# A change to a kernel

A Trainium2 kernel in Tile for eight cores. Each change is traced through the code before it is run; then its result is given, and at the end why.

## The inputs

From the reference program:

~~~python
D_MODEL = 1024
BATCH = 1
SEQ = 1024
DEPTH = 1
GDN_HEADS = 4
GDN_DK = 128
GDN_DV = 128
GDN_CONV = 4
GDN_CHUNK = 64
HG_HEADS = 4
HG_DF = 128
HG_DI = 128
HG_CHUNK = 16
N_BRANCH = 2
NORM_EPS = 1e-6
GDN_QK = GDN_HEADS * GDN_DK
GDN_V = GDN_HEADS * GDN_DV
HG_F = HG_HEADS * HG_DF
HG_I = HG_HEADS * HG_DI
SPLIT_SIZES = [2 * GDN_QK + GDN_V,
               GDN_HEADS,
               GDN_HEADS,
               GDN_V,
               HG_F,
               HG_F,
               HG_I,
               HG_I,
               N_BRANCH * D_MODEL]
IN_COLS = sum(SPLIT_SIZES)
SPLIT_IDX = [int(v) for v in np.cumsum(SPLIT_SIZES)[:-1]]
kernel_name = "hybrid_gdn_hgrn2_gated_merge"
_drawn_inputs = setup_float32
def setup_float32(seed: int = 0) -> dict:
    key = jax.random.key(0)
    ks = jax.random.split(key, 12)
    f32 = jnp.float32
    x = jax.random.normal(ks[0], (BATCH, SEQ, D_MODEL), f32)
    norm_w = 1.0 + 0.02 * jax.random.normal(ks[1], (DEPTH, D_MODEL), f32)
    w_in = jax.random.normal(ks[2], (DEPTH, D_MODEL, IN_COLS), f32) * D_MODEL ** -0.5
    conv_w = jax.random.normal(ks[3], (DEPTH, GDN_CONV, 2 * GDN_QK + GDN_V), f32) * GDN_CONV ** -0.5
    a_log = jnp.log(jax.random.uniform(ks[4], (DEPTH, GDN_HEADS), f32, 1.0, 16.0))
    dt = jnp.exp(jax.random.uniform(ks[5], (DEPTH, GDN_HEADS), f32, np.log(1e-3), np.log(1e-1)))
    dt_bias = dt + jnp.log(-jnp.expm1(-dt))
    gdn_norm_w = 1.0 + 0.02 * jax.random.normal(ks[6], (DEPTH, GDN_DV), f32)
    hg_lb_logits = 0.1 * jax.random.normal(ks[7], (DEPTH, HG_F), f32)
    hg_norm_w = 1.0 + 0.02 * jax.random.normal(ks[8], (DEPTH, HG_DI), f32)
    w_branch = jax.random.normal(ks[9], (DEPTH, N_BRANCH, GDN_V, D_MODEL), f32) * GDN_V ** -0.5
    w_out = jax.random.normal(ks[10], (DEPTH, D_MODEL, D_MODEL), f32) * D_MODEL ** -0.5
    final_norm_w = 1.0 + 0.02 * jax.random.normal(ks[11], (D_MODEL,), f32)
    return {"x": x, "norm_w": norm_w, "w_in": w_in, "conv_w": conv_w, "a_log": a_log,
            "dt_bias": dt_bias, "gdn_norm_w": gdn_norm_w, "hg_lb_logits": hg_lb_logits,
            "hg_norm_w": hg_norm_w, "w_branch": w_branch, "w_out": w_out,
            "final_norm_w": final_norm_w}
def setup_float32(seed=0):
    import zlib
    import numpy as np
    out = dict(_drawn_inputs(seed))
    spreads = {}
    factors = {'norm_w': 3.095, 'gdn_norm_w': 8.0, 'hg_norm_w': 8.0, 'final_norm_w': 2.827}
    for name, (base, spread) in spreads.items():
        noise = np.random.default_rng([zlib.crc32(name.encode()), seed]).standard_normal(out[name].shape)
        drawn = base * np.exp(spread * noise) if base else spread * noise
        out[name] = __import__('jax').numpy.asarray(drawn.astype(out[name].dtype))
    for name, factor in factors.items():
        out[name] = (out[name] * factor).astype(out[name].dtype)
    return out
def setup_inputs():
    return {k: jnp.asarray(v).astype(jnp.bfloat16) for k, v in setup_float32(0).items()}
~~~

## The kernel

This version passes the check below. Parts that the changes do not touch are left out, as marked.

~~~python
import numpy as np
import ml_dtypes
import concourse.bass as bass
from concourse import mybir
from concourse.replica_groups import PhysicalAddress, crosses_d2d, dma_engine_bitmask_d2d, get_dma_mask_from_physical, logical_to_physical_core_id
AF = mybir.ActivationFunctionType
ALU = mybir.AluOpType
AX = mybir.AxisListType
BF = mybir.dt.bfloat16
F32 = mybir.dt.float32
U16 = mybir.dt.uint16
GROUP = [list(range(8))]
EPS = 1e-6
LEVELS = (1, 2, 4, 8, 16, 32, 64)
def input_shard_spec():
    return {
        "x": (None, "hbm", None),
        "a_log": (None, ("core_a", "core_b")),
        "dt_bias": (None, ("core_a", "core_b")),
    }
def _consts():
    r = np.arange(128)
    j, i = r[:, None], r[None, :]
    ident = (j == i).astype(np.float32)
    U = (j <= i).astype(np.float32)
    SU = (j > i).astype(np.float32)
    LM = []
# ... lines 28 to 42 left out
def kernel(tc, ins, outs):
# ... lines 44 to 52 left out
    with tc.sbuf_pool(name="sb", bufs=1) as sb, tc.psum_pool(name="ps", bufs=1) as pp:
        def after(inst, *deps):
            for d in deps:
                tc.add_manual_dep(inst.ins, d.ins.name, mybir.DependencyInfo(mybir.DependencyClass.NoSync, mybir.DependencyReason.DATA), reason="order")
            return inst
        def tap(name, tag, dt=F32):
            return pp.tile([128, 512 if dt == F32 else 1024], dt, name=name, tag=tag, bufs=2)
        idt = sb.tile([128, 256], BF, name="idt")
# ... lines 61 to 63 left out
        xta = sb.tile([128, 4, 1024], BF, name="xta", tag="xA")
        xt = [xta[:, t, :] for t in range(4)]
        xhl = sb.tile([32, 128], BF, name="xhl")
        nrows = sb.tile([8, 128], BF, name="nrows")
        rows = sb.tile([12, 128], BF, name="rows")
        pc = sb.tile([128, 16], F32, name="pct")
        W12 = sb.tile([128, 8, 392], BF, name="W12", tag="wB")
        W1, W2 = W12[:, :, 8:136], W12[:, :, 136:392]
        WAB = W12[:, :, 0:8]
# ... lines 73 to 82 left out
        alog = sb.tile([128, 1], BF, name="alog")
        dtb = sb.tile([128, 1], BF, name="dtb")
        nc.gpsimd.dma_start(out=alog[:], in_=ins["a_log"][:, :].to_broadcast([128, 1]))
        nc.gpsimd.dma_start(out=dtb[:], in_=ins["dt_bias"][:, :].to_broadcast([128, 1]))
        cf = sb.tile([128, cf_np.shape[1]], F32, name="cft")
        h_s = pid_s // 2
        WCa = sb.tile([128, 5, 8, 128], BF, name="WCa", tag="wA")
        WC = {nm: WCa[:, i, :, :] for i, nm in enumerate("kqvhf")}
        def wload(dst, off):
            nc.sync.dma_start(out=dst, in_=wv[:, :, bass.ds(h_s * 128 + off, 128)])
# ... lines 93 to 98 left out
        evh = sb.tile([32, 8, 128], BF, name="evh", tag="ev1")
# ... lines 100 to 104 left out
        rows2 = sb.tile([2, 128], BF, name="rows2")
# ... lines 106 to 109 left out
        HS = cf[0:32, 512:516]
# ... lines 111 to 113 left out
        cb = sb.tile([128, cb_np.shape[1] - 256], BF, name="cbt")
        nc.sync.dma_start(out=cb[:], in_=cb_d[:, 256:])
        LM = [cb[:, l * 128:128 + l * 128] for l in range(8)]
# ... lines 117 to 120 left out
        WG = sb.tile([128, 8, 2048], BF, name="WG")
        for k in range(8):
            nc.sync.dma_start(out=WG[:, k, :], in_=wv[:, k, 4104:6152])
        WB = sb.tile([128, 8, 1024], BF, name="WB")
# ... lines 125 to 127 left out
        xo = sb.tile([128, 1024], BF, name="xo")
        nc.sync.dma_start(out=xo[:], in_=x[bass.ds(h_s * 128, 128), :])
        fnw = sb.tile([128, 1024], BF, name="fnw")
        nc.sync.dma_start(out=fnw[:], in_=ins["final_norm_w"][:].rearrange("(o d) -> o d", o=1).to_broadcast([128, 1024]))
        WOh = []
        for k in range(2):
            WOh.append(sb.tile([128, 4, 1024], BF, name=f"WO{k}", tag="w" + "AB"[k]))
            nc.sync.dma_start(out=WOh[k][:],
                              in_=ins["w_out"][0].rearrange("(k p) e -> p k e", p=128)[:, k * 4:k * 4 + 4, :])
        mhalf = sb.tile([128, 16], F32, name="mhalf")
        nc.gpsimd.memset(mhalf[:, 0:8], -0.5)
        nc.gpsimd.memset(mhalf[:, 8:16], 0.5)
        zb = sb.tile([128, 128], BF, name="zb")
        nc.vector.memset(zb[:], 0.0)
        wz = sb.tile([128, 512], BF, name="wz")
        nc.vector.memset(wz[:], 0.0)
        send = sb.tile([128, 2, 4, 2, 128], BF, name="send")
        nc.vector.memset(send[:], 0.0)
        ssx = sb.tile([128, 8], F32, name="ssx")
        nc.vector.memset(ssx[:], 1.0)
        epst = sb.tile([128, 1], F32, name="epst")
        nc.vector.memset(epst[:], EPS)
        oneb = sb.tile([128, 1], BF, name="oneb")
        nc.vector.memset(oneb[:], 1.0)
        junk = sb.tile([128, 512], BF, name="junk")
        pid_i = nc.vector.memset(junk[:, bass.ds(pid_v // 2, 1)], 0.0)
        def rsqrt(dst, src, n, scale, eps):
            tmp = sb.tile([128, 16], F32, name=f"rs{n}_{dst.tensor.name}")
            nc.gpsimd.tensor_scalar(out=tmp[:, 0:n], in0=src, scalar1=scale, scalar2=eps, op0=ALU.mult, op1=ALU.add)
            nc.gpsimd.tensor_tensor(out=dst, in0=tmp[:, 0:n], in1=mhalf[:, 0:n], op=ALU.pow)
        xnT = sb.tile([128, 8, 516], BF, name="xnT")
        scr = sb.tile([128, 2, 1024], BF, name="scr", tag="xB")
        nw = sb.tile([128, 8], F32, name="nw")
        lnx = sb.tile([128, 8], F32, name="lnx")
        rsx = sb.tile([128, 8], F32, name="rsx")
# ... lines 163 to 167 left out
        for t in range(4):
# ... lines 169 to 172 left out
            if t == 3:
                rpw = tap("rpw", "g", BF)
                nc.tensor.transpose(rpw[:, 0:12], rows[:], ident[0:12, 0:12])
                rw = sb.tile([128, 12], F32, name="rw")
# ... lines 177 to 196 left out
        dg = sb.tile([128, 12, 128], BF, name="dg")
# ... lines 198 to 205 left out
        ssh = sb.tile([32, 1], F32, name="ssh")
        sh_i = nc.vector.scalar_tensor_tensor(out=scr[0:32, 1, 0:128], in0=xh, scalar=1.0, in1=xh, op0=ALU.mult, op1=ALU.mult, accum_out=ssh[:])
        rrow = sb.tile([128, 516], F32, name="rrow")
# ... lines 209 to 214 left out
        hi = sb.tile([128, 4, 128], BF, name="hi")
        hqT = sb.tile([128, 512], BF, name="hqT")
        zz = sb.tile([128, 4, 256], BF, name="zz")
        SEG = {"q": 0, "k": 1, "v": 2}
        def proj_c(nm):
            pm = tap(f"pm{nm}", "h")
            ph = tap(f"ph{nm}", "f")
            for k in range(8):
                pc_m[nm, k] = nc.tensor.matmul(pm[:], lhsT=WC[nm][:, k, :], rhs=xnT[:, k, 4:516], start=(k == 0), stop=(k == 7))
            for k in range(8):
                nc.tensor.matmul(ph[:, 0:4], lhsT=WC[nm][:, k, :], rhs=xnT[:, k, 0:4], start=(k == 0), stop=(k == 7))
            pcs = sb.tile([128, 516], BF, name=f"pc{nm}", tag="pcs", bufs=3)
            after(nc.vector.tensor_tensor(out=pcs[:, 0:4], in0=ph[:, 0:4], in1=rrow[:, 0:4], op=ALU.mult), vz_i)
            pi_ = nc.vector.tensor_tensor(out=pcs[:, 4:516], in0=pm[:], in1=rrow[:, 4:516], op=ALU.mult)
            after(pi_, vz_i)
            pcs_[nm] = pcs
        cv_m, pc_m = {}, {}
        def conv(nm):
            cv = tap(f"cv{nm}", "f")
            for tp_ in range(4):
                m_ = nc.tensor.matmul(cv[:], lhsT=dg[:, tp_ * 3 + SEG[nm], :], rhs=pcs_[nm][:, 1 + tp_:513 + tp_], start=(tp_ == 0), stop=(tp_ == 3))
                if tp_ == 0:
                    cv_first[nm] = m_
                cv_m[nm, tp_] = m_
            chT[nm] = sb.tile([128, 512], BF, name=f"{nm}T")
            return after(nc.scalar.activation(out=chT[nm][:], in_=cv[:], func=AF.Silu), pre18)
        pm = tap("pmk", "h")
        for lo in (0, 128, 256, 384):
            for k in range(8):
                m_ = nc.tensor.matmul(pm[:, lo:lo + 128], lhsT=WC["k"][:, k, :], rhs=xnT[:, k, 4 + lo:132 + lo], start=(k == 0), stop=(k == 7))
                if lo == 384 and k == 0:
                    after(m_, pka_i, hp_i)
                if lo == 384 and k == 4:
                    for t in range(4):
                        prr_i = after(nc.tensor.transpose(prr[:, t * 128:(t + 1) * 128], rsx[:, t:t + 1].to_broadcast([128, 128]), IDf), m_)
                    prh = tap("prh", "g")
                    prh_i = after(nc.tensor.matmul(prh[:, 0:4], lhsT=ssh[:].to_broadcast([32, 128]), rhs=HS, start=True, stop=True), prr_i)
                if lo == 384 and k == 5:
                    after(m_, prh_i)
            pka_i = m_
        rr_i = nc.vector.tensor_copy(rrow[:, 4:516], prr[:])
        after(nc.scalar.activation(out=lnx[:, 4:8], in_=prh[:, 0:4], func=AF.Ln, scale=1.0 / 1024, bias=epst[:]), rsx_i)
# ... lines 257 to 261 left out
        pcs = sb.tile([128, 516], BF, name="pck", tag="pcs", bufs=3)
        pcs_["k"] = pcs
        pck_i = nc.vector.tensor_tensor(out=pcs[:, 4:516], in0=pm[:], in1=rrow[:, 4:516], op=ALU.mult)
        after(nc.vector.tensor_tensor(out=pcs[:, 0:4], in0=ph[:, 0:4], in1=rrow[:, 0:4], op=ALU.mult), pck_i)
        ab2 = sb.tile([128, 4, 2], F32, name="ab2")
# ... lines 267 to 269 left out
        ua = sb.tile([128, 4], F32, name="ua")
        nc.vector.tensor_scalar(out=ua[:], in0=ab2[:, :, 0], scalar1=dtb[:], scalar2=None, op0=ALU.add)
        na = sb.tile([128, 4], F32, name="na")
        nc.vector.scalar_tensor_tensor(out=na[:], in0=ua[:], scalar=-1.0, in1=ua[:], op0=ALU.mult, op1=ALU.min)
        ea = sb.tile([128, 1], F32, name="ea")
        ea_i = after(nc.scalar.activation(out=ea[:], in_=alog[:], func=AF.Exp), rsx_i)
        e4 = sb.tile([128, 4], F32, name="e4")
        nc.scalar.activation(out=e4[:], in_=na[:], func=AF.Exp)
        l4 = sb.tile([128, 4], F32, name="l4")
        l4_i = nc.scalar.activation(out=l4[:], in_=e4[:], func=AF.Ln, bias=1.0)
        bb = sb.tile([128, 4], F32, name="bb")
        nc.vector.tensor_scalar(out=bb[:], in0=ab2[:, :, 1], scalar1=-1.0, scalar2=80.0, op0=ALU.mult, op1=ALU.min)
        be = sb.tile([128, 4], F32, name="be")
        be_i = nc.scalar.activation(out=be[:], in_=bb[:], func=AF.Exp)
        pre0 = after(nc.scalar.preload_act_table_set("exp_and_others"), l4_i, be_i, ea_i, rsh_i)
        nbe = sb.tile([128, 4], F32, name="nbe")
        nc.vector.tensor_scalar(out=nbe[:], in0=be[:], scalar1=-1.0, scalar2=-1.0, op0=ALU.mult, op1=ALU.add)
        sp = sb.tile([128, 4], F32, name="sp")
        nc.vector.scalar_tensor_tensor(out=sp[:], in0=ua[:], scalar=0.0, in1=l4[:], op0=ALU.max, op1=ALU.add)
        g = sb.tile([128, 4], F32, name="g")
# ... lines 290 to 292 left out
        gs = sb.tile([128, 4, 128], F32, name="gs", tag="f5", bufs=4)
# ... lines 294 to 301 left out
        thk = sb.tile([128, 512], BF, name="thk", tag="f5", bufs=4)
        thk_i = after(nc.scalar.activation(out=thk[:], in_=cvk[:], func=AF.Tanh, scale=0.5), pre0)
        kT = sb.tile([128, 512], BF, name="kT")
        kT_i = nc.vector.scalar_tensor_tensor(out=kT[:], in0=thk[:], scalar=1.0, in1=cvk[:], op0=ALU.add, op1=ALU.mult)
        E = sb.tile([128, 4, 128], BF, name="E")
# ... lines 307 to 311 left out
        sq = sb.tile([128, 2, 512], BF, name="sq", tag="f5", bufs=4)
        sq_i = nc.vector.tensor_tensor(out=sq[:, 0, :], in0=kT[:], in1=kT[:], op=ALU.mult)
        pss = tap("pss", "g")
        for t in range(4):
            pss_last = nc.tensor.matmul(pss[:, t:t + 1], lhsT=sq[:, 0, t * 128:(t + 1) * 128], rhs=oneb[:], start=True, stop=True)
        pss_i = pss_last
        pg = tap("pg", "i")
        pg0_i = after(nc.tensor.matmul(pg[:, 0:4], lhsT=Uf, rhs=g[:], start=True, stop=True), pss_last)
        pg1_i = nc.tensor.matmul(pg[:, 4:8], lhsT=SUf, rhs=g[:], start=True, stop=True)
        pg_i = nc.tensor.matmul(pg[:, 8:12], lhsT=ONEf, rhs=g[:], start=True, stop=True)
        eg = sb.tile([128, 12], F32, name="eg")
        eg_i = after(nc.scalar.activation(out=eg[:], in_=pg[:, 0:12], func=AF.Exp), pre0)
        pre18 = after(nc.scalar.preload_act_table_set("silu_and_others"), E_i, thk_i, eg_i)
        ss = sb.tile([128, 8], F32, name="ss")
        ccd = sb.tile([128, 4], F32, name="ccd")
        nc.vector.scalar_tensor_tensor(out=ccd[:], in0=pss[:, 0:4], scalar=4.0 * EPS, in1=nbe[:], op0=ALU.add, op1=ALU.mult)
        ncc = sb.tile([128, 4], F32, name="ncc")
        ncc_i = nc.vector.reciprocal(ncc[:], ccd[:])
        cc = sb.tile([128, 4], F32, name="cc")
        N = sb.tile([128, 4, 128], BF, name="N")
        VZ = sb.tile([128, 4, 2, 128], BF, name="VZ")
        V0 = sb.tile([128, 4, 128], BF, name="V0")
        m4 = lambda m: m.unsqueeze(1).to_broadcast([128, 4, 128])
        m2 = lambda m: m.unsqueeze(1).to_broadcast([128, 2, 128])
        NL = [None] + [sb.tile([128, 4, 128], BF, name=f"NL{l}") for l in range(1, 7)]
        X1 = sb.tile([128, 4, 128], BF, name="X1")
        p24 = []
        for hh in range(2):
            p2 = tap(f"p2_{hh}", "i")
            p24.append(p2[:].rearrange("p (t g c) -> p t g c", t=2, g=2))
        for hh in range(2):
            hs = slice(2 * hh, 2 * hh + 2)
            for t in (2 * hh, 2 * hh + 1):
                n_i = nc.vector.scalar_tensor_tensor(out=N[:, t, :], in0=pKK[:, t * 128:(t + 1) * 128], scalar=ncc[:, t:t + 1], in1=E[:, t, :], op0=ALU.mult, op1=ALU.mult)
            nc.vector.tensor_tensor(out=V0[:, hs, :], in0=N[:, hs, :], in1=m2(LM[0]), op=ALU.mult)
            vz_i = nc.vector.tensor_tensor(out=V0[:, hs, :], in0=V0[:, hs, :], in1=m2(ident), op=ALU.add)
            if hh == 0:
                vz0_i = vz_i
            else:
                n3_i = n_i
            first = None
            for t2 in range(2):
                m_ = nc.tensor.matmul(p24[hh][:, t2, 1, :], lhsT=V0[:, 2 * hh + t2, :], rhs=ident, start=(first is None), stop=False, skip_group_check=True)
                if first is None:
                    first = m_
                else:
                    after(m_, first)
            z0_i = nc.scalar.activation(out=VZ[:, hs, 1, :], in_=p24[hh][:, :, 1, :], func=AF.Copy)
            if hh == 0:
                p20_i = m_
            else:
                p21_i = m_
            nc.vector.tensor_tensor(out=NL[1][:, hs, :], in0=N[:, hs, :], in1=m2(LM[1]), op=ALU.mult)
        after(nc.vector.tensor_scalar(out=ss[:, 0:4], in0=pss[:, 0:4], scalar1=4.0 * EPS, scalar2=None, op0=ALU.add), vz_i)
        after(nc.vector.tensor_scalar(out=cc[:], in0=ncc[:], scalar1=-1.0, scalar2=None, op0=ALU.mult), vz_i)
        vs = [None] * 7
        p1m = {}
        for l in range(1, 7):
            if l == 1:
                nc.vector.tensor_tensor(out=NL[2][:], in0=N[:], in1=m4(LM[2]), op=ALU.mult)
                nc.vector.tensor_tensor(out=NL[3][:], in0=N[:], in1=m4(LM[3]), op=ALU.mult)
            elif l < 5:
                after(nc.vector.tensor_tensor(out=NL[l + 2][:], in0=N[:], in1=m4(LM[l + 2]), op=ALU.mult), vs[l - 1])
            Vl = lambda t: V0[:, t, :] if l == 1 else VZ[:, t, 0, :]
            for hh in range(2):
                hs = slice(2 * hh, 2 * hh + 2)
                p1 = tap(f"p1_{l}{hh}", "g")
                for t2 in range(2):
                    t = 2 * hh + t2
                    p1m[l, hh, t2] = after(nc.tensor.matmul(p1[:, t2 * 128:(t2 + 1) * 128], lhsT=NL[l][:, t, :], rhs=VZ[:, t, 1, :], start=True, stop=True), p21_i)
                nc.scalar.activation(out=X1[:, hs, :], in_=p1[:, 0:256].rearrange("p (t c) -> p t c", t=2), func=AF.Copy)
                for t2 in range(2):
                    t = 2 * hh + t2
                    if l < 6:
                        nc.tensor.matmul(p24[hh][:, t2, 1, :], lhsT=Vl(t), rhs=X1[:, t, :], start=False, stop=False, skip_group_check=True)
                for t2 in range(2):
                    t = 2 * hh + t2
                    lastmm = nc.tensor.matmul(p24[hh][:, t2, 0, :], lhsT=X1[:, t, :], rhs=Vl(t), start=False, stop=(l == 6 and t2 == 1), skip_group_check=True)
                if l < 6:
                    nc.scalar.activation(out=VZ[:, hs, 1, :], in_=p24[hh][:, :, 1, :], func=AF.Copy)
                vs[l] = nc.vector.tensor_tensor(out=VZ[:, hs, 0, :], in0=p24[hh][:, :, 0, :], in1=V0[:, hs, :], op=ALU.add)
        V = VZ[:, :, 0, :]
        vlast = lastmm
        phf = tap("phf", "h")
        for k in range(8):
            m_ = nc.tensor.matmul(phf[:], lhsT=WC["f"][:, k, :], rhs=xnT[:, k, 4:516], start=(k == 0), stop=(k == 7))
            after(m_, pka_i if k < 4 else pE_i if k == 4 else pg0_i)
            if k == 5:
                after(pg1_i, m_)
            elif k == 6:
                after(m_, pg1_i)
                after(pg_i, m_)
            elif k == 7:
                after(m_, pg_i)
        fx = sb.tile([128, 512], F32, name="fx", tag="f5", bufs=4)
        fx_i = after(nc.vector.tensor_tensor(out=fx[:], in0=phf[:], in1=rrow[:, 4:516], op=ALU.mult), vz0_i)
        after(n3_i, fx_i)
        th = sb.tile([128, 512], F32, name="th", tag="f5", bufs=4)
        after(nc.scalar.activation(out=th[:], in_=fx[:], func=AF.Tanh, scale=0.5), pre18, z0_i)
        PP = sb.tile([128, 512], F32, name="PP")
        after(nc.vector.tensor_scalar(out=PP[:], in0=th[:], scalar1=0.5, scalar2=0.5, op0=ALU.mult, op1=ALU.add), vz_i)
        khT = sb.tile([128, 512], BF, name="khT")
        after(nc.scalar.activation(out=khT[:], in_=th[:], func=AF.Copy, scale=-0.5, bias=0.5), z0_i)
        pq = tap("phq", "h")
        for k in range(8):
            after(nc.tensor.matmul(pq[:], lhsT=WC["h"][:, k, :], rhs=xnT[:, k, 4:516], start=(k == 0), stop=(k == 7)), pss_i)
        after(nc.vector.tensor_tensor(out=hqT[:], in0=pq[:], in1=rrow[:, 4:516], op=ALU.mult), vz_i)
        pn = tap("pn", "h")
        for t in range(4):
            for k in range(8):
                after(nc.tensor.matmul(pn[:, t * 128:(t + 1) * 128], lhsT=xnT[:, k, 4 + t * 128:132 + t * 128], rhs=W1[:, k, :], start=(k == 0), stop=(k == 7)), p21_i)
            nc.scalar.activation(out=hi[:, t, :], in_=pn[:, t * 128:(t + 1) * 128], func=AF.Copy, scale=rsx[:, t:t + 1])
        rpn = tap("rpn", "f", BF)
        nc.tensor.transpose(rpn[:, 0:2], rows2[:], ident[0:2, 0:2])
        rw2 = sb.tile([128, 2], F32, name="rw2")
        nc.vector.tensor_copy(rw2[:], rpn[:, 0:2])
        skd = sb.tile([128, 4], F32, name="skd")
        nc.vector.tensor_tensor(out=skd[:], in0=cc[:], in1=eg[:, 4:8], op=ALU.mult)
        pkn = tap("pkn", "f", BF)
        for t in range(4):
            nc.tensor.transpose(pkn[:, t * 128:(t + 1) * 128], kT[:, t * 128:(t + 1) * 128], ident)
        neg_ = sb.tile([128, 4], F32, name="neg_")
        nc.gpsimd.tensor_scalar(out=neg_[:], in0=eg[:, 0:4], scalar1=-1.0, scalar2=None, op0=ALU.mult)
        dgl = sb.tile([128, 4, 128], BF, name="dgl")
        for t in range(4):
            nc.gpsimd.tensor_scalar(out=dgl[:, t, :], in0=ident, scalar1=eg[:, 8 + t:9 + t], scalar2=None, op0=ALU.mult)
        R = sb.tile([128, 4, 256], BF, name="R")
        kd = sb.tile([128, 4, 128], BF, name="kd")
        for t in range(4):
            nc.scalar.activation(out=R[:, t, 128:256], in_=pkn[:, t * 128:(t + 1) * 128], func=AF.Copy, scale=neg_[:, t:t + 1])
            nc.scalar.activation(out=kd[:, t, :], in_=pkn[:, t * 128:(t + 1) * 128], func=AF.Copy, scale=skd[:, t:t + 1])
        proj_c("v")
        after(p1m[2, 0, 0], pc_m["v", 1])
        conv("v")
        vT = chT["v"]
        svr = sb.tile([128, 4], F32, name="svr")
        svr_i = nc.gpsimd.tensor_tensor(out=svr[:], in0=ss[:, 0:4], in1=mhalf[:, 8:12], op=ALU.pow)
        pvn = tap("pvn", "f", BF)
        for t in range(4):
            nc.tensor.transpose(pvn[:, t * 128:(t + 1) * 128], vT[:, t * 128:(t + 1) * 128], ident)
        for t in range(4):
            nc.scalar.activation(out=R[:, t, 0:128], in_=pvn[:, t * 128:(t + 1) * 128], func=AF.Copy, scale=svr[:, t:t + 1])
        zz_i, zm = [], {}
        def zproj(t, tag, pz=None):
            lo = 0 if pz is None else 256
            if pz is None:
                pz = tap(f"pz{t}", tag)
            for k in range(8):
                m_ = nc.tensor.matmul(pz[:, lo:lo + 256], lhsT=xnT[:, k, 4 + t * 128:132 + t * 128], rhs=W2[:, k, :], start=(k == 0), stop=(k == 7))
                if k in (0, 4):
                    zm[t, k] = m_
            if t != 2:
                for t_ in ((2, 3) if t == 3 else (t,)):
                    o = 256 if t_ == 3 else 0
                    zz_i.append(nc.scalar.activation(out=zz[:, t_, :], in_=pz[:, o:o + 256], func=AF.Copy, scale=rsx[:, t_:t_ + 1]))
            return pz
        zproj(0, "f")
        proj_c("q")
        qT_i = conv("q")
        qT = chT["q"]
        nc.scalar.activation(out=sq[:, 1, :], in_=qT[:], func=AF.Square)
        psq = tap("psq", "f")
        for t in range(4):
            nc.tensor.matmul(psq[:, t:t + 1], lhsT=sq[:, 1, t * 128:(t + 1) * 128], rhs=oneb[:], start=True, stop=True)
        nc.vector.tensor_scalar(out=ss[:, 4:8], in0=psq[:, 0:4], scalar1=EPS, scalar2=None, op0=ALU.add)
        pKQ = tap("pKQ", "f")
        for t in range(4):
            s_ = slice(t * 128, (t + 1) * 128)
            kq_i = nc.tensor.matmul(pKQ[:, s_], lhsT=kT[:, s_], rhs=qT[:, s_], start=True, stop=True)
            if t == 0:
                kq0_i = kq_i
        Eu = sb.tile([128, 4, 128], BF, name="Eu")
        Eu_i = nc.gpsimd.tensor_tensor(out=Eu[:], in0=E[:], in1=m4(UPb), op=ALU.mult)
        aq = sb.tile([128, 4, 128], BF, name="aq")
        for t in range(4):
            s_ = slice(t * 128, (t + 1) * 128)
            nc.vector.scalar_tensor_tensor(out=aq[:, t, :], in0=pKQ[:, s_], scalar=cc[:, t:t + 1], in1=Eu[:, t, :], op0=ALU.mult, op1=ALU.mult)
        egb = sb.tile([128, 4], BF, name="egb")
        nc.gpsimd.tensor_copy(egb[:], eg[:, 0:4])
        pGr = tap("pGr", "f", BF)
        for t in range(4):
            nc.tensor.transpose(pGr[:, t * 128:(t + 1) * 128], egb[:, t:t + 1].to_broadcast([128, 128]), ident)
        qeG = sb.tile([128, 512], BF, name="qeG")
        nc.vector.tensor_tensor(out=qeG[:], in0=pGr[:, 0:512], in1=qT[:], op=ALU.mult)
        UW = sb.tile([128, 4, 256], BF, name="UW")
        for hf_ in range(2):
            pu = tap(f"pu{hf_}", "g")
            for t2 in range(2):
                t = hf_ * 2 + t2
                nc.tensor.matmul(pu[:, t2 * 256:(t2 + 1) * 256], lhsT=V[:, t, :], rhs=R[:, t, :], start=True, stop=True)
            dst = UW[:, hf_ * 2:hf_ * 2 + 2, :]
            src = pu[:].rearrange("p (t c) -> p t c", t=2)
            nc.scalar.activation(out=dst, in_=src, func=AF.Copy)
        pT = tap("pT", "i")
        for t in range(4):
            pT_i = nc.tensor.matmul(pT[:, t * 128:(t + 1) * 128], lhsT=UW[:, t, 128:256], rhs=kd[:, t, :], start=True, stop=True)
            if t == 0:
                after(pT_i, cv_first["q"])
            elif t == 1:
                after(cv_m["q", 1], pT_i)
            elif t == 2:
                after(pT_i, cv_m["q", 1])
        zproj(1, "i")
        TT = sb.tile([128, 4, 128], BF, name="TT")
        TT_i = nc.vector.tensor_tensor(out=TT[:].rearrange("p t c -> p (t c)"), in0=pT[:], in1=dgl[:].rearrange("p t c -> p (t c)"), op=ALU.add)
        after(cv_m["q", 2], pT_i)
# ... lines 518 to 520 left out
        W2T = sb.tile([128, 4, 128], BF, name="W2T")
        nc.vector.tensor_tensor(out=W2T[:].rearrange("p t c -> p (t c)"), in0=pW2[:], in1=qeG[:], op=ALU.add)
        SP = [None] * 5
        xch = sb.tile([128, 128], BF, name="xch")
        xchH = sb.tile([128, 128], BF, name="xchH")
        SP[0] = sb.tile([128, 256], BF, name="SP0")
        nc.gpsimd.memset(SP[0][:, 0:128], 0.0)
        nc.gpsimd.tensor_copy(SP[0][:, 128:256], ident)
        for t in range(4):
            pS = tap(f"pS{t}", "g")
            smm = nc.tensor.matmul(pS[:, 0:256], lhsT=TT[:, t, :], rhs=SP[t][:], start=True, stop=False, skip_group_check=True)
            s3_i = nc.tensor.matmul(pS[:, 0:128], lhsT=kd[:, t, :], rhs=UW[:, t, 0:128], start=False, stop=True, skip_group_check=True)
            if t == 0:
                s0_i = s3_i
            if t < 3:
                SP[t + 1] = sb.tile([128, 256], BF, name=f"SP{t + 1}")
                nc.scalar.activation(out=SP[t + 1][:], in_=pS[:, 0:256], func=AF.Copy)
            else:
                nc.scalar.activation(out=xch[:, 0:128], in_=pS[:, 0:128], func=AF.Copy)
        after(zm[1, 0], s0_i)
        after(zm[1, 4], s3_i)
        pWP = tap("pWP", "i")
        WP = sb.tile([128, 4, 128], BF, name="WP")
# ... lines 544 to 547 left out
        for t in range(4):
            s_ = slice(t * 128, (t + 1) * 128)
            m_ = nc.tensor.matmul(oG[:, s_], lhsT=aq[:, t, :], rhs=UW[:, t, 0:128], start=(t == 0), stop=False, skip_group_check=True)
            if t == 0:
                first = m_
            else:
                after(m_, first)
            if t:
                nc.tensor.matmul(oG[:, s_], lhsT=W2T[:, t, :], rhs=SP[t][:, 0:128], start=False, stop=False, skip_group_check=True)
        SS = sb.tile([128, 512], F32, name="SS")
        nc.gpsimd.memset(SS[:], 1.0)
        f0 = sb.tile([128, 512], F32, name="f0", tag="f5", bufs=4)
        f0_i = nc.gpsimd.tensor_scalar(out=f0[:], in0=th[:], scalar1=0.5, scalar2=0.5, op0=ALU.mult, op1=ALU.add)
        TL = [f0[:]]
        after(f0_i, svr_i)
        for l in range(1, 8):
            n = 512 >> l
            tl = sb.tile([128, n], F32, name=f"TL{l}")
# ... lines 566 to 569 left out
        for l, h in enumerate(LEVELS):
            sel = lambda ap, par: ap.rearrange("p (b two h) -> p b two h", two=2, h=h)[:, :, par, :]
            tot = lambda par: TL[l].rearrange("p (b two) -> p b two", two=2)[:, :, par:par + 1].to_broadcast([128, 256 // h, h])
            qk = sb.tile([128, 512], BF, name=f"qk{l}")
            if l == 0:
                nc.gpsimd.tensor_copy(sel(qk[:], 0), sel(khT[:], 0))
            else:
                k_i = nc.gpsimd.tensor_tensor(out=sel(qk[:], 0), in0=sel(khT[:], 0), in1=sel(SS[:], 0), op=ALU.mult)
                if l == 4:
                    qk4_i = k_i
            nc.vector.tensor_tensor(out=sel(qk[:], 1), in0=sel(hqT[:], 1), in1=sel(PP[:], 1), op=ALU.mult)
            nc.gpsimd.tensor_tensor(out=sel(SS[:], 0), in0=sel(SS[:], 0), in1=tot(1), op=ALU.mult)
            nc.vector.tensor_tensor(out=sel(PP[:], 1), in0=sel(PP[:], 1), in1=tot(0), op=ALU.mult)
            qks.append(qk)
        qg = sb.tile([128, 4, 128], BF, name="qg")
        qg_i = nc.gpsimd.tensor_tensor(out=qg[:].rearrange("p t c -> p (t c)"), in0=hqT[:], in1=PP[:], op=ALU.mult)
        kdT = sb.tile([128, 512], BF, name="kdT")
        kd_i = nc.gpsimd.tensor_tensor(out=kdT[:], in0=khT[:], in1=SS[:], op=ALU.mult)
        after(Eu_i, kd_i)
        kd_i = Eu_i
        after(qg_i, kd_i)
        kd_i = qg_i
        xg = sb.tile([128, 8, 128], BF, name="xg")
        after(nc.gpsimd.tensor_tensor(out=xg[:], in0=xnT[:, :, bass.ds((pid_g // 2) * 128 + 4, 128)],
                                      in1=rrow[:, bass.ds((pid_g // 2) * 128 + 4, 128)].unsqueeze(1).to_broadcast([128, 8, 128]), op=ALU.mult), kd_i)
        pkd = tap("pkd", "h", BF)
        for t in range(4):
            nc.tensor.transpose(pkd[:, t * 128:(t + 1) * 128], kdT[:, t * 128:(t + 1) * 128], ident)
        hkd = sb.tile([128, 512], BF, name="hkd")
        nc.scalar.activation(out=hkd[:], in_=pkd[:, 0:512], func=AF.Copy)
        glh = TL[7]
        pSh = tap("pSh", "f")
        for t in range(4):
            nc.tensor.matmul(pSh[:, t * 128:(t + 1) * 128], lhsT=hkd[:, t * 128:(t + 1) * 128], rhs=hi[:, t, :], start=True, stop=True)
        SH = [None] * 5
        shbs = []
        for t in range(4):
            s_ = slice(t * 128, (t + 1) * 128)
            if t == 0:
                SH[1] = sb.tile([128, 128], F32, name="SH1")
                nc.vector.tensor_copy(SH[1][:], pSh[:, s_])
            else:
                SH[t + 1] = sb.tile([128, 128], F32, name=f"SH{t + 1}")
                dst = SH[t + 1][:] if t < 3 else xchH[:]
                xh_i = nc.vector.scalar_tensor_tensor(out=dst, in0=SH[t][:], scalar=glh[:, t:t + 1], in1=pSh[:, s_], op0=ALU.mult, op1=ALU.add)
            if t < 3:
                shb = sb.tile([128, 128], BF, name=f"shb{t + 1}")
                nc.gpsimd.tensor_copy(shb[:], SH[t + 1][:])
                shbs.append(shb)
        SMa = sb.tile([128, 4, 128], BF, name="SMa")
        nc.gpsimd.memset(SMa[:], 0.0)
        for l in (0, 1, 2, 3, 6, 7):
            psc = tap(f"psc{l}", "h")
            for t in range(4):
                s_ = slice(t * 128, (t + 1) * 128)
                m_ = nc.tensor.matmul(psc[:, s_], lhsT=(khT[:, s_] if l == 7 else qks[l][:, s_]), rhs=(hqT[:, s_] if l == 7 else qks[l][:, s_]),
                                      start=True, stop=True)
            if l == 0:
                after(cv_first["q"], m_)
            elif l == 1:
                after(kq0_i, m_)
            if l == 6:
                for ll, h in ((5, 32), (4, 16)):
                    for t in range(4):
                        for b in range(0, 128, 2 * h):
                            o = t * 128 + b
                            nc.tensor.matmul(psc[b:b + h, o + h:o + 2 * h], lhsT=qks[ll][:, o:o + h], rhs=qks[ll][:, o + h:o + 2 * h], start=True, stop=True)
            msk = LM[7] if l == 6 else (ident if l == 7 else LM[l])
            sma_i = nc.vector.copy_predicated(out=SMa[:], mask=m4(msk.bitcast(U16)), data=v4(psc[:]))
            if l == 6:
                sma6_i = sma_i
        oH = tap("oH", "h")
        first = None
        for t in range(4):
            omm = nc.tensor.matmul(oH[:, t * 128:(t + 1) * 128], lhsT=SMa[:, t, :], rhs=hi[:, t, :], start=(first is None), stop=False, skip_group_check=True)
            if first is None:
                first = oh_first = omm
            else:
                after(omm, first)
        for t in range(3):
            omm = nc.tensor.matmul(oH[:, (t + 1) * 128:(t + 2) * 128], lhsT=qg[:, t + 1, :], rhs=shbs[t][:], start=False, stop=False, skip_group_check=True)
            after(omm, first)
        zproj(3, "f", zproj(2, "f"))
        erq = sb.tile([128, 4], F32, name="erq")
        nc.gpsimd.tensor_scalar(out=erq[:], in0=ss[:, 4:8], scalar1=128.0 * EPS, scalar2=None, op0=ALU.mult)
        DD = sb.tile([128, 4], F32, name="DD")
        after(nc.vector.tensor_copy(DD[:, 1:2], glh[:, 0:1]), xh_i)
        after(nc.vector.tensor_tensor(out=DD[:, 2:3], in0=glh[:, 0:1], in1=glh[:, 1:2], op=ALU.mult), xh_i)
        nc.vector.tensor_tensor(out=DD[:, 3:4], in0=DD[:, 2:3], in1=glh[:, 2:3], op=ALU.mult)
        SIN = sb.tile([128, 256], BF, name="SIN")
        evS = [sb.tile([128, 8, 128], BF, name=f"evS{i_}", tag=f"ev{i_}") for i_ in range(2)]
        with tc.collective(replica_groups=GROUP, shared_outs=[evS[0][:], evS[1][:]], sems=2) as ccx:
            for i_, src in ((0, xch), (1, xchH)):
                inc = ccx.remote_dma_broadcast_einops(evS[i_][:], src[:], remote_sem=ccx.sems[i_], repeat="R p f -> S p R f")
            sins = []
            for i_ in (0, 1):
                ccx.wait_inc(ccx.sems[i_], inc, acquire=[evS[i_][:]])
                sins.append(nc.vector.tensor_scalar(out=SIN[:, i_ * 128:(i_ + 1) * 128].unsqueeze(1), in0=evS[i_][:, bass.ds((pid_v // 2) * 2, 1), :], scalar1=smask, scalar2=None, op0=ALU.mult))
        for t in range(4):
            gmm = after(nc.tensor.matmul(oG[:, t * 128:(t + 1) * 128], lhsT=(W2T if t == 0 else WP)[:, t, :], rhs=SIN[:, 0:128], start=False, stop=(t == 3), skip_group_check=True))
        after(sma6_i, sins[0])
        after(oh_first, gmm)
        SD = sb.tile([128, 4, 128], BF, name="SD")
        for t in range(4):
            if t:
                sd_i = nc.vector.tensor_scalar(out=SD[:, t, :], in0=SIN[:, 128:256], scalar1=DD[:, t:t + 1], scalar2=None, op0=ALU.mult)
            hmm = nc.tensor.matmul(oH[:, t * 128:(t + 1) * 128], lhsT=qg[:, t, :], rhs=(SD[:, t, :] if t else SIN[:, 128:256]), start=False, stop=(t == 3), skip_group_check=True)
            after(hmm, gmm)
            if t == 0:
                hmm0 = hmm
        TG = sb.tile([128, 16, 128], BF, name="TG")
        tgs = []
        gm = {}
        def gate(c, dep):
            pgt = tap(f"pgt{c}", "g" if c < 2 else "f")
            for d in range(4):
                for k in range(8):
                    m_ = nc.tensor.matmul(pgt[:, d * 128:(d + 1) * 128], lhsT=WG[:, k, (c * 4 + d) * 128:(c * 4 + d + 1) * 128], rhs=xg[:, k, :], start=(k == 0), stop=(k == 7))
                    if k == 0 and d == 0 and dep is not None:
                        after(m_, dep)
                    gm[c, d, k] = m_
            tgs.append(after(nc.scalar.activation(out=TG[:, c * 4:c * 4 + 4, :], in_=v4(pgt[:]), func=AF.Tanh, scale=0.5), pre18))
            return m_
        def gaff(c, dep):
            return after(nc.vector.tensor_scalar(out=TG[:, c * 4:c * 4 + 4, :], in0=TG[:, c * 4:c * 4 + 4, :], scalar1=0.5, scalar2=0.5, op0=ALU.mult, op1=ALU.add), dep)
        sso = sb.tile([128, 8], F32, name="sso")
        yn = sb.tile([128, 2, 4, 128], BF, name="yn")
        yo = sb.tile([128, 2, 4, 128], BF, name="yo")
        fbs = []
        gl_ = hmm
        for b, o_ in ((0, oG), (1, oH)):
            c_ = slice(b * 4, b * 4 + 4)
            for t in range(4):
                s_ = slice(t * 128, (t + 1) * 128)
                acc = sso[:, b * 4 + t:b * 4 + t + 1]
                sq_o = nc.scalar.activation(out=junk[:, 128:256], in_=o_[:, s_], func=AF.Square, accum_out=acc)
            if b == 0:
                sqg_i = sq_o
            else:
                sqh_ = sq_o
        sz = sb.tile([128, 4, 256], BF, name="sz")
        for b in range(2):
            sz_i = after(nc.scalar.activation(out=sz[:, :, b * 128:b * 128 + 128], in_=zz[:, :, b * 128:b * 128 + 128], func=AF.Silu), pre18, sqg_i)
        for b in range(2):
            c_ = slice(b * 4, b * 4 + 4)
            tf = sb.tile([128, 4], F32, name=f"tf{b}")
            if b == 0:
                tf0_i = nc.vector.scalar_tensor_tensor(out=tf[:], in0=sso[:, c_], scalar=1.0 / 128, in1=erq[:], op0=ALU.mult, op1=ALU.add)
            else:
                nc.vector.tensor_scalar(out=tf[:], in0=sso[:, c_], scalar1=1.0 / 128, scalar2=EPS, op0=ALU.mult, op1=ALU.add)
            fb = sb.tile([128, 4], F32, name=f"fb{b}")
            nc.gpsimd.tensor_tensor(out=fb[:], in0=tf[:], in1=mhalf[:, 0:4], op=ALU.pow)
            fbs.append(fb)
        after(sins[1], tf0_i)
        gate(0, gmm)
        after(oh_first, gm[0, 0, 2])
        after(gm[0, 0, 3], omm)
        after(hmm0, gm[0, 2, 7])
        after(gm[0, 3, 0], hmm)
        gate(1, gm[0, 3, 7])
        rcv = [sb.tile([128, 8, 128], BF, name=f"rcv{b}", tag=f"ev{b}") for b in range(2)]
        with tc.collective(replica_groups=GROUP, shared_outs=[rcv[0][:], rcv[1][:]], sems=2) as ccy:
            for b, o_ in ((0, oG), (1, oH)):
                fb = fbs[b]
                for t in range(4):
                    if b == 0:
                        yn_i = nc.vector.scalar_tensor_tensor(out=yn[:, b, t, :], in0=o_[:, t * 128:(t + 1) * 128], scalar=fb[:, t:t + 1],
                                                              in1=sz[:, t, b * 128:(b + 1) * 128], op0=ALU.mult, op1=ALU.mult)
                        after(yn_i, sd_i)
                    else:
                        after(nc.scalar.activation(out=yn[:, b, t, :], in_=o_[:, t * 128:(t + 1) * 128], func=AF.Copy, scale=fb[:, t:t + 1]), sz_i)
                if b == 1:
                    for u in range(2):
                        nc.vector.tensor_tensor(out=yn[:, b, 2 * u:2 * u + 2, :], in0=yn[:, b, 2 * u:2 * u + 2, :], in1=sz[:, 2 * u:2 * u + 2, 128:256], op=ALU.mult)
                py = tap(f"py{b}", "i", BF)
                for t in range(4):
                    py_i = after(nc.tensor.transpose(py[:, t * 128:(t + 1) * 128], yn[:, b, t, :], ident), gm[1, 0, 7] if b == 0 else gm[2, 3, 7])
                if b == 0:
                    after(gm[1, 1, 0], py_i)
                    gate(2, gm[1, 3, 7])
                else:
                    gl_ = gate(3, py_i)
                snd_i = nc.vector.tensor_scalar(out=send[:, b, :, bass.ds(pid_v % 2, 1), :], in0=v4(py[:, 0:512]).unsqueeze(2), scalar1=rw2[:, b:b + 1],
                                                scalar2=None, op0=ALU.mult)
                inc = ccy.remote_dma_broadcast_einops(rcv[b][:], send[:, b].rearrange("p h s c -> p (h s) c"), remote_sem=ccy.sems[b], rearrange="R P S F -> S P R F")
            for c in range(2):
                gaf_i = gaff(c, snd_i)
            for b in range(2):
                ccy.wait_inc(ccy.sems[b], inc, acquire=[rcv[b][:]])
                yo_i = after(nc.vector.tensor_copy(yo[:, b], rcv[b][:].rearrange("p (h s) f -> p h s f", s=2)[:, :, bass.ds(pid_v % 2, 1), :].rearrange("p h o f -> p h (o f)")), gaf_i)
                if b == 0:
                    gaf_i = gaff(2, yo_i)
            gaff(3, yo_i)
        mT = sb.tile([128, 8, 128], BF, name="mT")
        for c in range(2):
            mm_ = []
            for b in (0, 1):
                pb = tap(f"pb{c}{b}", "gi"[b])
                for d in range(4):
                    for h in range(4):
                        pb_i = nc.tensor.matmul(pb[:, d * 128:(d + 1) * 128], lhsT=WB[:, b * 4 + h, (c * 4 + d) * 128:(c * 4 + d + 1) * 128], rhs=yo[:, b, h, :], start=(h == 0), stop=(h == 3))
                        after(pb_i, pbl if (c, b) == (1, 0) else gl_)
                pbl = pb_i
                mb = sb.tile([128, 4, 128], BF, name=f"mb{c}{b}", tag=("mb", "sr")[c], bufs=2)
                mb_i = after(nc.vector.tensor_tensor(out=mb[:], in0=TG[:, b * 8 + c * 4:b * 8 + c * 4 + 4, :], in1=v4(pb[:]), op=ALU.mult), yo_i)
                mm_.append(mb)
                if c == 1 and b == 0:
                    after(mb_i, mt_i)
            mt_i = nc.vector.tensor_tensor(out=mT[:, c * 4:c * 4 + 4, :], in0=mm_[0][:], in1=mm_[1][:], op=ALU.add)
        ssf = sb.tile([128, 4], F32, name="ssf")
        parts = ((0, 512, "h"), (512, 256, "h"), (768, 256, "f"))
        hw = sb.tile([128, 1024], F32, name="hw")
        for e, (lo, n, tag) in enumerate(parts):
            po = tap(f"po{e}", tag)
            nc.tensor.matmul(po[:, 0:n], lhsT=ident, rhs=xo[:, lo:lo + n], start=True, stop=False)
            for k in range(8):
                m_ = nc.tensor.matmul(po[:, 0:n], lhsT=mT[:, k, :], rhs=WOh[k // 4][:, k % 4, lo:lo + n], start=False, stop=(k == 7))
                if k == 4 and e:
                    after(m_, po_i)
            po_i = m_
# ... lines 790 to 793 left out
        tfr = sb.tile([128, 1], F32, name="tfr")
        tfr_i = nc.vector.tensor_tensor(out=tfr[:], in0=ssf[:, 3:4], in1=ssf[:, 2:3], op=ALU.add)
        after(hw_i, tfr_i)
        rf = sb.tile([128, 1], F32, name="rf")
        nc.gpsimd.tensor_tensor(out=rf[:], in0=tfr[:], in1=mhalf[:, 0:1], op=ALU.pow)
        ev = [sb.tile([128, 8, 512], BF, name=f"evo{e}", tag="x" + "AB"[e]) for e in range(2)]
        hos = []
        for e in range(2):
            ho = sb.tile([128, 512], BF, name=f"ho{e}")
# ... lines 803 to 805 left out
        def store(ranks, e, lo=0, n=512):
            ranks = sorted(ranks)
            blk = lambda r: (r % 2) * 4 + r // 2
            while ranks:
                r1 = ranks.pop(0)
                r2 = next((r for r in ranks if blk(r) > blk(r1)), None)
                if r2 is None:
                    bs, rs = slice(blk(r1), blk(r1) + 1), slice(r1, r1 + 1)
                else:
                    ranks.remove(r2)
                    bs, rs = slice(blk(r1), blk(r2) + 1, blk(r2) - blk(r1)), slice(r1, r2 + 1, r2 - r1)
                nc.sync.dma_start(out=out_b[:, bs, e * 512 + lo:e * 512 + lo + n], in_=ev[e][:, rs, lo:lo + n])
# ... lines 818 to 847 left out
~~~

## The check

Each version is built for the chip and then run in the instruction-level simulator with its race detector on. The run must end, and the outputs must be finite and agree with the reference within bounds. A version can fail by a data race, a semaphore race, a deadlock, NaN or inf, wrong values, a read of memory that it has not written, or a refusal by the build. The simulator fills memory that was never written with NaN and refuses most reads of bytes that still belong to an earlier tile. Tile gives a tile its slot at its first write; tiles of one tag take their slots in the order in which the code first writes them, while other ready work may be reordered; a deadlock over slots is found when the kernel is built.

## Change 1, to the kernel above

~~~diff
--- before.py
+++ after.py
@@ -365,7 +365,7 @@
         after(nc.vector.tensor_scalar(out=ss[:, 0:4], in0=pss[:, 0:4], scalar1=4.0 * EPS, scalar2=None, op0=ALU.add), vz_i)
         after(nc.vector.tensor_scalar(out=cc[:], in0=ncc[:], scalar1=-1.0, scalar2=None, op0=ALU.mult), vz_i)
         vs = [None] * 7
-        p1m = {}
+        p1m, p2m = {}, {}
         for l in range(1, 7):
             if l == 1:
                 nc.vector.tensor_tensor(out=NL[2][:], in0=N[:], in1=m4(LM[2]), op=ALU.mult)
@@ -383,7 +383,8 @@
                 for t2 in range(2):
                     t = 2 * hh + t2
                     if l < 6:
-                        nc.tensor.matmul(p24[hh][:, t2, 1, :], lhsT=Vl(t), rhs=X1[:, t, :], start=False, stop=False, skip_group_check=True)
+                        m_ = nc.tensor.matmul(p24[hh][:, t2, 1, :], lhsT=Vl(t), rhs=X1[:, t, :], start=False, stop=False, skip_group_check=True)
+                        p2m.setdefault((l, hh), m_)
                 for t2 in range(2):
                     t = 2 * hh + t2
                     lastmm = nc.tensor.matmul(p24[hh][:, t2, 0, :], lhsT=X1[:, t, :], rhs=Vl(t), start=False, stop=(l == 6 and t2 == 1), skip_group_check=True)
@@ -441,7 +442,8 @@
             nc.scalar.activation(out=R[:, t, 128:256], in_=pkn[:, t * 128:(t + 1) * 128], func=AF.Copy, scale=neg_[:, t:t + 1])
             nc.scalar.activation(out=kd[:, t, :], in_=pkn[:, t * 128:(t + 1) * 128], func=AF.Copy, scale=skd[:, t:t + 1])
         proj_c("v")
-        after(p1m[2, 0, 0], pc_m["v", 1])
+        after(p1m[2, 0, 0], pc_m["v", 2])
+        after(p2m[1, 1], pc_m["v", 2])
         conv("v")
         vT = chT["v"]
         svr = sb.tile([128, 4], F32, name="svr")
@@ -458,8 +460,7 @@
                 pz = tap(f"pz{t}", tag)
             for k in range(8):
                 m_ = nc.tensor.matmul(pz[:, lo:lo + 256], lhsT=xnT[:, k, 4 + t * 128:132 + t * 128], rhs=W2[:, k, :], start=(k == 0), stop=(k == 7))
-                if k in (0, 4):
-                    zm[t, k] = m_
+                zm[t, k] = m_
             if t != 2:
                 for t_ in ((2, 3) if t == 3 else (t,)):
                     o = 256 if t_ == 3 else 0
@@ -624,6 +625,8 @@
                 s_ = slice(t * 128, (t + 1) * 128)
                 m_ = nc.tensor.matmul(psc[:, s_], lhsT=(khT[:, s_] if l == 7 else qks[l][:, s_]), rhs=(hqT[:, s_] if l == 7 else qks[l][:, s_]),
                                       start=True, stop=True)
+                if l == 0 and t == 0:
+                    pass
             if l == 0:
                 after(cv_first["q"], m_)
             elif l == 1:
@@ -677,6 +680,8 @@
             after(hmm, gmm)
             if t == 0:
                 hmm0 = hmm
+            elif t == 1:
+                hmm1 = hmm
         TG = sb.tile([128, 16, 128], BF, name="TG")
         tgs = []
         gm = {}
@@ -722,10 +727,11 @@
             fbs.append(fb)
         after(sins[1], tf0_i)
         gate(0, gmm)
-        after(oh_first, gm[0, 0, 2])
-        after(gm[0, 0, 3], omm)
+        after(oh_first, gm[0, 0, 7])
+        after(gm[0, 1, 0], omm)
+        after(hmm1, gm[0, 3, 3])
         after(hmm0, gm[0, 2, 7])
-        after(gm[0, 3, 0], hmm)
+        after(gm[0, 3, 4], hmm)
         gate(1, gm[0, 3, 7])
         rcv = [sb.tile([128, 8, 128], BF, name=f"rcv{b}", tag=f"ev{b}") for b in range(2)]
         with tc.collective(replica_groups=GROUP, shared_outs=[rcv[0][:], rcv[1][:]], sems=2) as ccy:
~~~

### Trace

1. Hunks in order.
 - `p1m, p2m = {}, {}`: a new Python dict only.
 - Level loop: the product into `p24[hh][:, t2, 1, :]` (tag "i", two banks) is named `m_`, and `p2m.setdefault((l, hh), m_)` keeps the t2=0 one.
 - After `proj_c("v")`: the edge on `p1m[2, 0, 0]` moves from `pc_m["v", 1]` to `pc_m["v", 2]`, and `p2m[1, 1]` gets an edge from `pc_m["v", 2]`.
 - `zproj`: `zm[t, k]` is stored for all k.
 - `psc` loop: an `if` whose body is `pass`.
 - `hmm1` names the t=1 product into `oH` (tag "h").
 - After `gate(0, gmm)`: `oh_first` follows `gm[0,0,7]`, `gm[0,1,0]` follows the last `omm`, `hmm1` follows `gm[0,3,3]`, and `gm[0,3,4]` follows the last `hmm`. `hmm0` after `gm[0,2,7]` stays. No shape, tile, tag or semaphore changes.

2. Names. Could `m_` in the level loop spoil a later reader? `p20_i` and `p21_i` were bound before it. The next use, in the `phf` loop, assigns `m_` before reading it. `p2m[1, 1]` exists, since l=1, hh=1 satisfies `l < 6`; `setdefault` keeps t2=0. `pc_m["v", 2]` is bound inside `proj_c("v")`, which precedes the lookup. The only printed uses of `zm` are `zm[1, 0]` and `zm[1, 4]`, with unchanged values. The `pass` emits nothing.

3. Are the new edges legal as NoSync edges? Each joins two TensorE matmuls, so queue order can carry it. The Trainium skill's TensorE page says matmuls start and end in program order, and only weight loads are pulled ahead. No cross-engine wait was removed.

4. Does `p2m[1,1]` after `pc_m["v",2]` close a cycle? The latter needs the weights `WC["v"]`, `xnT` and a slot of tag "h" for `pmv`. The printed order there is phf, phq, pn, pmv, with two slots: pn follows phf, and pmv follows phq. The slot of phq is freed by the `hqT` product, held by `after(..., vz_i)`. That `vz_i` is the hh=1 V0 add, which needs N, E and, through `n3_i`, `fx_i`. `fx` needs phf and `vz0_i`. None of these reads X1 or a level product.

5. pn must be first written before pmv: its matmuls are `after(..., p21_i)`, the hh=1 transposes of V0, which precede level 1. pn's slot comes from phf, freed by `fx`. So everything up to `pc_m["v",2]` runs without `p2m[1,1]`. `ph` for v (tag "f") is written after all eight pm products in code and is not needed for k=2. The moved edge on `p1m[2,0,0]` has the same ancestor. No cycle.

6. Order inside the p24 bank. Only t2=0 has the new edge, but both write one bank of one tile, where by the Tile page two TensorE instructions get queue order, so t2=1 stays behind it at l=1, hh=1. Both have `start=False` and disjoint columns, and the single `start=True` transpose precedes them, since they read X1, which comes from the `VZ` copy of its result. By the PSUM page, a product without first_mm adds where the bit is set and clears nothing. Either order would give the same sums. The `VZ` copy reads both column blocks and depends on both.

7. Now the gate chain. gmm → `gm[0,0,0..7]` → `oh_first` → `omm` → `gm[0,1,0]`. The d=0 products need WG, xg and a "g" slot left by pS tiles, whose readers are the SP and xch copies. None needs oH. `oh_first` also needs SMa, whose l=6 update follows `sins[0]`; gmm needs `sins[0]` too. That is acyclic.

8. `hmm0` follows `gm[0,2,7]`, `hmm1` follows `gm[0,3,3]`, and `gm[0,3,4]` follows `hmm` of t=3. Does t=3 need anything past `gm[0,3,3]`? It needs `SD[3]` from SIN, hence `sins[1]`, which follows `tf0_i`. `tf0_i` needs the oG squares and erq. oG is finished by gmm, before gate 0. Nothing there waits on pgt0 or on oH. `gate(1, gm[0,3,7])` comes after. No cycle.

9. Could t=2 or t=3 go before t=1 now that only t=1 is held at k=3? No: all four write one bank of the tile oH, where by the Tile page two TensorE instructions get queue order. They write disjoint column blocks of oH with `start=False`, and the bit clear was done by `oh_first`. t=3 carries `stop=True`, but the page says last_mm has no observable effect, and the calls set `skip_group_check=True`. The ScalarE squares of oH are written after all four, and Tile orders two engines on one bank of a tensor, so no read falls inside.

10. The mid-group split. Pausing d=3 between k=3 and k=4 lets `hmm` run; it writes the oH bank, not pgt0, so pgt0's bits stand. gate 1 is in another tile and waits for `gm[0,3,7]`.

11. What of `gm[0,1,0]` held while d=2 is ready? All d share one bank of pgt0, and each k=0 has `start=True`, which clears the whole bank's bits. If `gm[0,2,0]` ran during the wait for omm, and d=1 then began, d=2's partial sum would be overwritten. No printed `after` orders d=2 behind d=1, but both write one bank of the tile pgt0, where by the Tile page two TensorE instructions get queue order, so d=2 stays behind d=1.

12. Compared with the old placement: it paused d=0 itself at k=3. The new edges finish d=0 before anything: `gm[0,1,0]` follows omm, which follows `oh_first`, which follows `gm[0,0,7]`. The kept line `after(gm[1,1,0], py_i)` holds a d=1 in the same way for a long wait on yn, and that version's sums come out right. So the hazard needs a scheduler behaviour that queue order rules out and the known result speaks against. With d=0 whole, the exposure is smaller than before.

13. Weighing: no slot, semaphore, operand or byte changes, and no cycle was found. The riskiest new order is `gm[0,1,0]` behind `omm` in a bank with several starts; the line nearest to closing it is `after(oh_first, gm[0,0,7])`, which completes d=0 first. The `pc_m["v", 2]` edges close through `vz_i` and `p21_i`. The expectation is that the version passes, with a remaining chance of wrong sums in the gate bank.

Verdict before the run: it passes the check (chance of passing: 83 in 100).

### Result

The version passed the check.

## Why change 1 passed

A near version deadlocked:

~~~text
concourse.bass_interp.DeadlockException: Deadlock detected!
Tile WO1_168 (needed by I-169, InstDMACopy from kernel.py::135) is waiting for a slot of tag 'wB' of pool 'sb' (bufs=1); all of that tag's slots are held by W12_107.
If the tiles on a line above must be live at the same time, raise bufs= for their tag or give some of them another tag.
Core 0, ins I-763, InstMatmult from kernel.py::235 deadlocked waiting for instruction I-959, InstMatmult from kernel.py::626 to start in instruction I-763
Core 0, ins I-764, InstMatmult from kernel.py::235 deadlocked waiting for instruction I-808, InstMatmult from kernel.py::508 to start in instruction I-764
[cut]
~~~

From that version to this one:

~~~diff
--- before.py
+++ after.py
@@ -627,5 +627,5 @@
                                       start=True, stop=True)
                 if l == 0 and t == 0:
-                    after(m_, zm[1, 1])
+                    pass
             if l == 0:
                 after(cv_first["q"], m_)
@@ -732,5 +732,5 @@
         after(hmm1, gm[0, 3, 3])
         after(hmm0, gm[0, 2, 7])
-        after(gm[0, 3, 0], hmm)
+        after(gm[0, 3, 4], hmm)
         gate(1, gm[0, 3, 7])
         rcv = [sb.tile([128, 8, 128], BF, name=f"rcv{b}", tag=f"ev{b}") for b in range(2)]
~~~

The place where it could most easily have broken is the `psc` loop. For l=0 the printed line `after(cv_first["q"], m_)` makes q's first convolution product wait for psc0's t=3 product. `after(pT_i, cv_first["q"])` makes pT's t=0 product wait for that convolution. TT reads all of pT, pS0 needs TT, and `after(zm[1, 0], s0_i)` holds the first product of zproj(1) behind pS0. So psc0 must not wait for anything in `zm[1, ...]`.

Here `if l == 0 and t == 0:` holds only `pass`, so no edge runs back, and the widened `zm[t, k] = m_` only stores names.

In the near version that line was `after(m_, zm[1, 1])`. The message shows I-763, a conv product, waiting for I-959 of the psc loop; by the code that is `cv_first["q"]` waiting for psc0's t=3. I-764 waits for I-808, pT's t=1 product. That t=3 and t=1 also stall behind their tile's first write is likely; the message does not print that link. WO1 waiting for W12 in tag 'wB' is likely a consequence, since zproj still has to read W2. The rule, that a ring of order edges never starts, comes from the code and the message. The other line that differs, `after(gm[0, 3, 0], hmm)`, holds a gate product, and no printed line makes psc0 wait for a gate product, so it does not explain these waits. That the line `after(m_, zm[1, 1])` alone deadlocks is not run.

The trace in hindsight. The forecast was right. For the ring through the `psc` loop, step 2 decided it: "The `pass` emits nothing", and the printed uses of `zm` are only `zm[1, 0]` and `zm[1, 4]`. Steps 4, 5, 7 and 8 found no ring. The trace did not follow the q chain from psc0 to pT, TT and zproj(1), where the near version broke. Step 12 compares the two versions wrongly. In the old version queue order in pgt0's bank kept d=1, d=2 and d=3 behind d=0, and `after(gm[0, 3, 0], hmm)` held d=3 as well, so none was free to clear d=0's bits. The new edges are not what finishes d=0 "before anything" either: queue order in pgt0's bank already puts the first products of d=1, d=2 and d=3 behind `gm[0, 0, 7]`. Step 12's "the exposure is smaller than before" is unsupported: the d=0 pause went and d=3 is now paused between k=3 and k=4, but queue order keeps the other starts in pgt0's own bank out of both pauses. The doubt of step 11 is closed by queue order in pgt0's bank and not only for the simulated schedule; on a chip it is not run. Step 7's "g" slot order rests partly on left-out lines.

To carry over. When an order edge between matmuls is added or moved, follow the existing edges from the held instruction onward, through the tiles that later products read, and check that they do not lead back to the instruction it must wait for.
